# A change to a kernel

A Trainium2 kernel in raw Bass. Each change is traced through the code before it is run; then its result is given, and at the end why.

## The inputs

From the reference program:

~~~python
D_MODEL = 1024
BATCH = 1
SEQ = 256
DEPTH = 1
DEC_BATCH = 8
DEC_SEQ = 1
PAST_LEN = 2048
PAGE_SIZE = 128
N_META = 16
D_POOL = D_MODEL // 2
N_POOL_GROUPS = 4
POOL_GROUP = D_POOL // N_POOL_GROUPS
POOL_WINDOWS = (2, 4, 8, 16)
POOL_BUF = max(POOL_WINDOWS) - 1
D_CONV = D_MODEL // 2
CONV_WIDTH = 3
CONV_BUF = CONV_WIDTH - 1
D_IN_PROJ = D_POOL + 3 * D_CONV + 2 * D_MODEL
N_EXPERTS = 32
TOP_K = 4
D_FF = D_MODEL
SWIGLU_LIMIT = 7.0
SWIGLU_ALPHA = 1.702
MOE_BLOCK = 128
RMS_EPS = 1e-5
kernel_name = 'hybrid_pool_shortconv_moe_step'
_drawn_inputs = setup_inputs
def setup_inputs(seed: int = 0) -> dict:
    key = jax.random.key(seed)
    ks = jax.random.split(key, 24)
    n = jax.random.normal
    f32 = jnp.float32
    return {
        'x_prompt': n(ks[0], (BATCH, SEQ, D_MODEL), f32),
        'x_sample': n(ks[1], (DEC_BATCH, DEC_SEQ, D_MODEL), f32),
        'state_pool': n(ks[2], (DEPTH, DEC_BATCH, POOL_BUF, D_POOL), f32),
        'state_conv': n(ks[3], (DEPTH, DEC_BATCH, CONV_BUF, D_CONV), f32),
        'meta_tokens': n(ks[4], (N_META, D_MODEL), f32),
        'g_mix': 1.0 + 0.01 * n(ks[5], (DEPTH, D_MODEL), f32),
        'w_in': n(ks[6], (DEPTH, D_MODEL, D_IN_PROJ), f32) * D_MODEL ** -0.5,
        'w_pool_grp': n(ks[7], (DEPTH, N_POOL_GROUPS, POOL_GROUP, POOL_GROUP), f32) * POOL_GROUP ** -0.5,
        'pool_scale': 1.0 + 0.02 * n(ks[8], (DEPTH, D_POOL), f32),
        'w_pool_up': n(ks[9], (DEPTH, D_POOL, D_MODEL), f32) * D_POOL ** -0.5,
        'w_conv': n(ks[10], (DEPTH, CONV_WIDTH, D_CONV), f32) * CONV_WIDTH ** -0.5,
        'w_conv_out': n(ks[11], (DEPTH, D_CONV, D_MODEL), f32) * D_CONV ** -0.5,
        'w_o': n(ks[12], (DEPTH, D_MODEL, D_MODEL), f32) * D_MODEL ** -0.5,
        'g_ffn': 1.0 + 0.01 * n(ks[13], (DEPTH, D_MODEL), f32),
        'w_router': n(ks[14], (DEPTH, D_MODEL, N_EXPERTS), f32) * D_MODEL ** -0.5,
        'b_router': 0.01 * n(ks[15], (DEPTH, N_EXPERTS), f32),
        'w_gu': n(ks[16], (DEPTH, N_EXPERTS, D_MODEL, 2 * D_FF), f32) * D_MODEL ** -0.5,
        'b_gu': 0.01 * n(ks[17], (DEPTH, N_EXPERTS, 2 * D_FF), f32),
        'w_down': n(ks[18], (DEPTH, N_EXPERTS, D_FF, D_MODEL), f32) * D_FF ** -0.5,
        'b_down': 0.01 * n(ks[19], (DEPTH, N_EXPERTS, D_MODEL), f32),
        'g_final': 1.0 + 0.01 * n(ks[20], (D_MODEL,), f32),
    }
def setup_inputs(seed=0):
    import zlib
    import numpy as np
    out = dict(_drawn_inputs(seed))
    spreads = {}
    factors = {'b_gu': 8.0, 'b_down': 8.0, 'g_final': 5.868}
    for name, (base, spread) in spreads.items():
        noise = np.random.default_rng([zlib.crc32(name.encode()), seed]).standard_normal(out[name].shape)
        drawn = base * np.exp(spread * noise) if base else spread * noise
        out[name] = __import__('jax').numpy.asarray(drawn.astype(out[name].dtype))
    for name, factor in factors.items():
        out[name] = (out[name] * factor).astype(out[name].dtype)
    return out
~~~

## The kernel

This version passes the check below. Parts that the changes do not touch are left out, as marked.

~~~python
from contextlib import ExitStack
import concourse.bass as bass
from concourse import mybir
ALU = mybir.AluOpType
ACT = mybir.ActivationFunctionType
AXX = mybir.AxisListType.X
F32 = mybir.dt.float32
F32R = mybir.dt.float32r
BF16 = mybir.dt.bfloat16
I32 = mybir.dt.int32
U32 = mybir.dt.uint32
P = 128
D = 1024
KT = D // P
HALF = 512
CH = HALF // P
META, PROMPT, SAMPLE = 16, 256, 8
TOK = PROMPT + SAMPLE
COLS = META + TOK
NT = 3
WINDOWS = (2, 4, 8, 16)
PBUF, CBUF, CW = 15, 2, 3
E, TOPK = 32, 4
SLOTS = 64
ROUNDS = -(-TOK // SLOTS)
# ... lines 26 to 32 left out
WIN_SLOTS = 6
LAST_BANKS = (6, 0, 2)
BIAS_BANKS = (6, 0, 6)
NCHUNK = 32
# ... lines 37 to 48 left out
def build(nc, x_prompt, x_sample, state_pool, state_conv, meta_tokens, g_mix, w_in, w_pool_grp, pool_scale,
          w_pool_up, w_conv, w_conv_out, w_o, g_ffn, w_router, b_router, w_gu, b_gu, w_down, b_down, g_final,
          y_prompt, y_sample, new_pool_prompt, new_conv_prompt, new_pool_sample, new_conv_sample):
    with ExitStack() as ctx:
        def sb(name, shape, dt=F32):
            return ctx.enter_context(nc.sbuf_tensor(name, shape, dt))
        def sem(name):
            return ctx.enter_context(nc.semaphore(name))
        with nc.sbuf_tensor("win_low", [P, WIN_SLOTS, 2 * D], F32R) as win_low, \
                nc.sbuf_tensor("win_high", [P, 2, 2 * D], F32R) as win_high, \
                nc.sbuf_tensor("h_high", [P, KT, COLS], F32R) as h_high, \
                nc.sbuf_tensor("values", [P, 10880 - KT * COLS], F32), \
                nc.sbuf_tensor("cb_high", [P, CH, TOK], F32R) as cb_high, \
                nc.sbuf_tensor("pa_low", [P, CH, TOK], F32R) as pa_low, \
                nc.sbuf_tensor("cb_low", [P, CH, TOK], F32R) as cb_low, \
                nc.sbuf_tensor("between", [P, 14336 - 10880 - 3 * CH * TOK], F32), \
                nc.sbuf_tensor("pa_high", [P, CH, TOK], F32R) as pa_high, \
                nc.sbuf_tensor("end_of_ring", [P, 8 * 2 * D - 14336 - CH * TOK], F32), \
                nc.sbuf_tensor("h_low", [P, KT, COLS], F32R) as h_low, \
                nc.sbuf_tensor("rest_of_half", [P, CH * D - KT * COLS], F32), \
                nc.sbuf_tensor("pool_low", [P, CH, D], F32R) as pool_low:
            pass
        with nc.sbuf_tensor("first_slots", [P, 4, 2 * D], F32), \
                nc.sbuf_tensor("wo_high_1", [P, KT, HALF], F32R) as wo_high_1, \
                nc.sbuf_tensor("wo_low_1", [P, KT, HALF], F32R) as wo_low_1, \
                nc.sbuf_tensor("second_slots", [P, 7, 2 * D], F32), \
                nc.sbuf_tensor("m_low", [P, KT, PROMPT], F32R) as m_low, \
# ... lines 76 to 81 stand in the diff
        with nc.sbuf_tensor("m_high", [P, 7, HALF], F32R) as m_high:
            pass
        XP = sb("XP", [P, 7, D], BF16)
        work = sb("work", [P, 2112])
        table = sb("table", [P, E, 2 * NT])
        bias_gu = sb("bias_gu", [P, E, 2, CH, 2])
        ident = sb("ident", [P, P])
        slot_no = sb("slot_no", [P, 2 * SLOTS])
        pick = sb("pick", [P, NT, SLOTS], BF16)
        first_scale = sb("first_scale", [P, 1])
        pick_twice = sb("pick_twice", [P, NT, 2 * SLOTS])
        XgT = sb("XgT", [P, KT, SLOTS])
        with nc.sbuf_tensor("below", [P, P], F32) as below:
            pass
        with nc.sbuf_tensor("junk", [P, 2 * NT * P], BF16) as junk, \
                nc.sbuf_tensor("before_spread", [P, NT * P], F32) as before_spread:
            pass
        spread = sb("spread", [P, NT, P], F32R)
        spread_last = sb("spread_last", [P, NT, P], F32R)
        slot_gate = sb("slot_gate", [P, 1])
        slot_gate_last = sb("slot_gate_last", [P, 1])
        actT = sb("actT", [P, CH, 2, SLOTS])
        with nc.sbuf_tensor("rest_high", [P, HALF], F32) as rest_high, \
                nc.sbuf_tensor("rest_low", [P, HALF], F32) as rest_low:
            pass
        tail_rows = rest_high
        y_high = sb("y_high", [P, HALF], F32R)
        y_low = sb("y_low", [P, HALF], F32R)
        params = sb("params", [P, 32])
        cur = sb("cur", [P, NT])
        cur_back = sb("cur_back", [P, 2 * NT])
# ... lines 113 to 118 stand in the diff
        poolT = work[:, 0:480].rearrange("p (c b r) -> p c b r", c=CH, r=PBUF)
        convT = work[:, 480:544].rearrange("p (c b r) -> p c b r", c=CH, r=CBUF)
        tails = sb("tails", [P, CH, TAILS])
        u_cols, cv_cols = tails[:, :, 0:PBUF + SAMPLE], tails[:, :, PBUF + SAMPLE:TAILS]
        scr_a = work[:, 1568:1840]
        scr_b = work[:, 1840:2112]
        x2T = work[:, 0:KT * TOK].rearrange("p (k t) -> p k t", t=TOK)
        down_last = gu_ring[:, 0:4, :].rearrange("p s (k n) -> p (s k) n", k=2)
        down_beside = sb("down_beside", [P, 2, D])
        dealt_rows = [down_ring[:, 1, HALF * h:HALF * h + HALF] for h in range(2)]
        g_fin_all = gu_ring[:, 4, 0:D]
        low = gu_ring[:, KT:2 * KT, :].rearrange("p k n -> p (k n)")
        uT = low[:, 2240:3360].rearrange("p (k t) -> p k t", t=COLS)
        cT = low[:, 3360:4480].rearrange("p (k t) -> p k t", t=COLS)
        bT = low[:, 4480:5536].rearrange("p (k t) -> p k t", t=TOK)
        cvT = low[:, 5536:6656].rearrange("p (k t) -> p k t", t=COLS)
# ... lines 135 to 144 left out
        one_rows = [work[32 * h:32 * h + 1, D:D + P] for h in range(2)]
# ... lines 146 to 152 left out
        samp_stage = work[0:SAMPLE, 0:D]
# ... lines 154 to 171 left out
        pick_first = route(1, SLOTS)
# ... lines 173 to 222 left out
        h_rounded = sem("h_rounded")
        h_ready = sem("h_ready")
        win_rounded = sem("win_rounded")
        win_first = sem("win_first")
        win_ready = sem("win_ready")
        z_done = sem("z_done")
# ... lines 229 to 290 left out
        spread_turned = sem("spread_turned")
        spread_ready = sem("spread_ready")
# ... lines 293 to 303 left out
        gu_product = sem("gu_product")
        act_ready = sem("act_ready")
        high_ready = sem("high_ready")
        low_ready = sem("low_ready")
        scattered = sem("scattered")
        added = sem("added")
# ... lines 310 to 315 stand in the diff
        last_row_landed = sem("last_row_landed")
        block = ctx.enter_context(nc.Block())
        def h_pieces(h):
            return [h[:, 4 * q:4 * q + 4, META + P * t:META + P * t + P] for t in range(2) for q in range(2)] + \
                [h[:, :, COLS - SAMPLE:COLS], h[:, :, 0:META]]
        def turned_pieces():
# ... lines 322 to 334 left out
        def _(sp):
# ... lines 336 to 349 left out
            for b in range(NCHUNK // 2):
                if b >= WIN_SLOTS:
                    sp.wait_ge(z_done, 2 * (b - WIN_SLOTS) + 2)
# ... lines 353 to 366 left out
            sp.wait_ge(z_done, 28)
# ... lines 368 to 371 left out
            sp.wait_ge(z_done, 32)
# ... lines 373 to 514 left out
            def down_quarters(i, e, landed):
                for q in range(CH):
                    sp.wait_ge(down_used, 4 * i + (q - 3))
                    sp.dma_start(down_ring[:, 2 * q:2 * q + 2, :], down_rows(e, 2 * q, 2)).then_inc(landed[q], 16)
# ... lines 519 to 537 left out
        def _(pool):
            nc.gpsimd.memset(ident[:], 0.0).then_inc(consts, 1)
            nc.gpsimd.memset(below[:], 1.0).then_inc(consts, 1)
            nc.gpsimd.memset(table[:], -1.0).then_inc(consts, 1)
# ... lines 542 to 544 left out
            nc.gpsimd.memset(table[:, :, NT:2 * NT], 0.0).then_inc(consts, 1)
# ... lines 546 to 549 left out
            nc.gpsimd.tensor_copy(slot_no[:], scr_a.bitcast(I32)[:, 0:2 * SLOTS]).then_inc(consts, 1)
# ... lines 551 to 553 left out
            nc.gpsimd.tensor_copy(first_chunk(win_high[:, 0, :]), first_chunk(gu_ring[:, 0, :])).then_inc(win_first, 1)
            for k in range(KT):
                pool.wait_ge(m_rounded, k + 1)
                nc.gpsimd.tensor_tensor(out=m_low[:, k, :].rearrange("p (t n) -> p t n", t=2),
                                        in0=mT[:, k, :].rearrange("p (t n) -> p t n", t=2),
                                        in1=m_high_of(k).bitcast(F32), op=ALU.subtract).then_inc(m_split, 1)
        @block.scalar
        def _(act):
# ... lines 562 to 577 left out
            def round_half(half):
                act.wait_ge(win_landed[0], 16)
                nc.scalar.activation(by_chunk(win_high[:, 0, :], half), by_chunk(gu_ring[:, 0, :], half),
                                     ACT.Copy).then_inc(win_rounded, 1)
            def round_block(b):
                act.wait_ge(win_landed[b % WIN_SLOTS], 16 * (b // WIN_SLOTS + 1))
                if b >= 2:
                    act.wait_ge(z_done, 2 * (b - 2) + 2)
                nc.scalar.activation(win_high[:, b % 2, :], gu_ring[:, b % WIN_SLOTS, :],
                                     ACT.Copy).then_inc(win_rounded, 1)
            def round_up(half):
                act.wait_ge(up_landed, 16)
                nc.scalar.activation(pool_high[:, 2 * half:2 * half + 2, :], pool_up[:, 2 * half:2 * half + 2, :],
                                     ACT.Copy).then_inc(up_rounded, 1)
            def round_convout(half):
                act.wait_ge(convout_landed[half], 16)
                nc.scalar.activation(conv_high[:, half, :], conv_out[:, half, :], ACT.Copy).then_inc(convout_rounded, 1)
            def keep_z(n):
                if n < 12:
                    dst = (uT, cT[:, :, NEAR:COLS], bT)[n // 4]
                    act.wait_ge(z_done, n + 1)
                    nc.scalar.activation(dst[:, n % 4, :], PS[:, n % 4, 0:COLS - first_column(n)],
                                         ACT.Copy).then_inc(z_kept, 1)
                elif n >= 16:
                    act.wait_ge(z_done, n + 1)
                    nc.scalar.activation(gatesT[:, n - 16, :], PS[:, n % 4, 0:TOK], ACT.Sigmoid).then_inc(z_kept, 1)
            for n, (high, turned) in enumerate(zip(h_pieces(h_high), turned_pieces())):
                act.wait_ge(x_turned, min(n + 1, 5))
                nc.scalar.activation(high, turned, ACT.Copy).then_inc(h_rounded, 1)
# ... lines 607 to 611 left out
            for b in range(NCHUNK // 2):
# ... lines 613 to 618 left out
                if b == 12:
                    round_up(0)
                    act.wait_ge(pa_ready, 4)
                    nc.scalar.activation(pa_high[:], paT, ACT.Copy).then_inc(pa_rounded, 1)
                if b == 13:
                    round_up(1)
                    nc.scalar.activation(cb_high[:], cbT, ACT.Copy).then_inc(cb_rounded, 1)
                if b == 15:
                    round_convout(1)
                if b == 4:
                    act.dma_start(wr[:].rearrange("p (m r) e -> p m r e", r=CH),
                                  w_router[0].rearrange("(m p r) e -> p m r e", p=P, r=CH)).then_inc(late_landed, 16)
                    act.dma_start(br_all[:], b_router.to_broadcast([P, E])).then_inc(late_landed, 16)
# ... lines 632 to 634 left out
            def round_wo(h, j):
                act.wait_ge(wo_landed[h], 16)
                nc.scalar.activation(wo_high[h][:, 4 * j:4 * j + 4, :], wo_half[h][:, 4 * j:4 * j + 4, :],
                                     ACT.Copy).then_inc(wo_rounded, 1)
            def round_m(k):
                act.wait_ge(summed, k + 1)
                nc.scalar.activation(m_high_of(k), mT[:, k, :].rearrange("p (t n) -> p t n", t=2),
                                     ACT.Copy).then_inc(m_rounded, 1)
# ... lines 643 to 654 left out
            for q in range(4):
                nc.scalar.activation(samp_stage[:, 256 * q:256 * q + 256], PS[32 * q:32 * q + SAMPLE, 4, 0:256],
                                     ACT.Copy).then_inc(samp_staged, 1)
# ... lines 658 to 674 left out
            def part(n, t, h):
# ... lines 676 to 680 left out
            def next_part(n, t, h):
# ... lines 682 to 684 left out
                nc.scalar.activation(dst, rests[(t, h)][rows, :], ACT.Copy).then_inc(second_part, 1)
            def keep_turned(n, t, h):
                act.wait_ge(x2_turned, n + 1)
                if t < 2:
                    nc.scalar.activation(x2T[:, CH * h:CH * h + CH, P * t:P * t + P],
                                         PS[:, TURN_BANKS[t][h], :].rearrange("p (k t) -> p k t", k=CH),
                                         ACT.Copy).then_inc(x2_kept, 1)
                else:
                    nc.scalar.activation(x2T[:, :, 2 * P:TOK],
                                         PS[:, 4, 0:KT * SAMPLE].rearrange("p (k t) -> p k t", k=KT),
                                         ACT.Copy).then_inc(x2_kept, 1)
# ... lines 696 to 705 left out
            for h in range(2):
                part(h, 2, h)
# ... lines 708 to 711 left out
            part(2, 0, 0)
            part(3, 0, 1)
# ... lines 714 to 722 left out
            def deal(h):
                nc.scalar.activation(dealt_rows[h].rearrange("t (r p) -> t r p", r=CH),
                                     Y[:, 1, HALF * h:HALF * h + HALF].rearrange("t (p r) -> t r p", r=CH),
                                     ACT.Copy).then_inc(rows_dealt, 1)
# ... lines 727 to 734 left out
            for h in range(2):
                part(4 + h, 1, h)
            for h in range(2):
                act.wait_ge(first_rest, 5 + h)
                next_part(4 + h, 1, h)
            act.wait_ge(shifted, 1)
            nc.scalar.activation(ex, ex, ACT.Exp).then_inc(exped, 1)
            def back(i, way=spread, gate=slot_gate, bank=4):
                act.wait_ge(spread_turned, i + 1)
# ... lines 744 to 752 stand in the diff
                nc.scalar.activation(sig, hgu[:, 0:HALF], ACT.Sigmoid, scale=ALPHA).then_inc(sig_ready, 1)
            def keep_gate(i, first, before=0):
                if not first:
                    sigmoid(before)
                act.wait_ge(gu_used, 8 * i + 8)
                if not first:
                    act.wait_ge(act_ready, before + 1)
                nc.scalar.activation(hgu[:, 0:HALF], PS[:, 0, :], ACT.Copy).then_inc(gate_kept, 1)
                if not first:
                    back(before)
            def item(i, before):
                keep_gate(i, False, before)
                high(before)
            act.wait_ge(tails_turned, 1)
            act.wait_ge(third_part, 6)
            nc.scalar.activation(tail_rows[0:TAILS, :], PS[0:TAILS, 3, :], ACT.Copy).then_inc(tails_kept, 1)
# ... lines 769 to 777 left out
            for t in range(NT):
                cols = P if t < 2 else SAMPLE
                for h in range(2):
                    nc.scalar.activation(GT[t][h][:, 0:cols], PS[0:E, 4, P * t:P * t + cols], ACT.Copy).then_inc(gt_kept, 1)
            act.wait_ge(stored, 16 * 6)
            item(1, 0)
            act.wait_ge(more_ready, 1)
            more = act.value_load(more_sb[0:1, 0:1], min_val=0, max_val=ROUNDS - 1)
            with act.Fori(0, more * E + (E - 3)) as m:
# ... lines 787 to 803 stand in the diff
        @block.tensor
        def _(pe):
            mm = nc.tensor.matmul
            pe.wait_ge(dve, 1)
            for _ in range(6):
                mm(PS[:, 2, :], XP[:, 6, 0:P], XP[:, 6, 0:HALF], start=True, stop=True)
            pe.wait_ge(gmix_landed, 32)
            pe.wait_ge(dve, 3)
            for h in range(2):
                last = mm(PS[:, h, :], one_rows[h], g_mix_rows[h], start=True, stop=True)
            last.then_inc(gmix_spread, 1)
            pe.wait_ge(consts, 8)
            def warm(n):
                for _ in range(n):
                    mm(PS[:, 2, 0:P], ident[:], ident[:], start=True, stop=True)
            warm(WARM[0])
            for t in range(NT):
                pe.wait_ge(normed, 1 + t)
                rows = P if t < 2 else SAMPLE + META
                for k in range(KT):
                    out = PS[:, 4 + 2 * t + k // 4, P * (k % 4):P * (k % 4) + P] if t < 2 else \
                        PS[:, 3, rows * k:rows * k + rows]
                    last = nc.tensor.transpose(out, XN1[0:rows, t, P * k:P * k + P], ident[0:rows, 0:rows])
# ... lines 827 to 829 left out
            def turn_small_rows():
                pe.wait_ge(rows_landed, 144)
                nc.tensor.transpose(PS[:, 4, 8:24], param_rows, ident[0:16, 0:16])
                by_r = gffn_rows.rearrange("m (p r) -> m r p", r=CH)
                for q in range(CH):
                    last = nc.tensor.transpose(PS[:, 4, 24:32].rearrange("p (m r) -> p r m", r=CH)[:, q, :], by_r[:, q, :],
                                               ident[0:2, 0:2])
                last.then_inc(rows_turned, 1)
                for j in range(CH):
                    last = nc.tensor.transpose(PS[:, 5, P * j:P * j + P],
                                               bgu_rows.rearrange("e (p j) -> e j p", j=CH)[:, j, :], ident[:])
                last.then_inc(rows_turned, 1)
                n = SAMPLE * PBUF
                for c in range(CH):
                    last = nc.tensor.transpose(PS[:, 6, n * c:n * c + n], pool_rows[:, P * c:P * c + P], ident[0:n, 0:n])
                last.then_inc(rows_turned, 1)
                n = SAMPLE * CBUF
# ... lines 847 to 853 stand in the diff
                    turn_small_rows()
                if n >= 4:
                    z_evacuated(pe, n - 4)
                w_high, w_low = (part.rearrange("p (k n) -> p k n", k=KT)
                                 for part in (win_high[:, b % 2, :], win_low[:, b % WIN_SLOTS, :]))
                parts = ((w_high, h_high), (w_high, h_low), (w_low, h_high))
                def product(k, part, first, final):
# ... lines 861 to 878 stand in the diff
                    pe.wait_ge(pm_ready, 4)
                    pe.wait_ge(grp_landed, 16)
                    for g in range(CH):
                        mm(PS[:, 4 + g, 0:TOK], grp[:, g, :], pmT[:, g, :], start=True, stop=True
                           ).then_inc(grp_done, 1)
            def branch(n, m, of, weights, values):
                parts = tuple(zip(weights, values))
                for k in range(CH):
                    for part, (w, x) in enumerate(parts):
                        last = mm(PS[:, 4 + n % 4, 0:TOK], of(w, k, m), x[:, k, :],
                                  start=(k == 0 and part == 0), stop=(k == CH - 1 and part == 2))
# ... lines 890 to 908 left out
            def out_highs(t, h, ks=range(KT)):
                for k in ks:
                    pe.wait_ge(wo_rounded, 2 * h + k // 4 + 1)
                    pe.wait_ge(m_rounded, k + 1)
                    mm(PS[:, 2 * t + h, :], m_high_of(k)[:, t, :], wo_high[h][:, k, :], start=(k == 0), stop=False)
                    pe.wait_ge(m_split, k + 1)
                    last = mm(PS[:, 2 * t + h, :], m_low[:, k, P * t:P * t + P], wo_high[h][:, k, :],
                              start=False, stop=False)
                return last
            def out_lows(t, h, ks=range(KT)):
                for k in ks:
                    pe.wait_ge(wo_split, 2 * h + k // 4 + 1)
                    last = mm(PS[:, 2 * t + h, :], m_high_of(k)[:, t, :], wo_low[h][:, k, :], start=False,
# ... lines 922 to 928 left out
            def turn_samples():
                for k in range(KT):
                    last = nc.tensor.transpose(PS[:, 4, SAMPLE * k:SAMPLE * k + SAMPLE], by_row(SAMPLE, 2, k),
                                               ident[0:SAMPLE, 0:SAMPLE])
                last.then_inc(x2_turned, 1)
            def turn_rows(t, h):
                for k in range(CH):
                    last = nc.tensor.transpose(PS[:, TURN_BANKS[t][h], P * k:P * k + P], by_row(P, t, CH * h + k),
                                               ident[:])
# ... lines 938 to 1025 left out
            for k in range(KT):
                pe.wait_ge(rows_dealt, k // CH + 1)
                last = mm(first_rows(k), dealt_rows[k // CH][:, P * (k % CH):P * (k % CH) + P], pick_first,
# ... lines 1029 to 1031 left out
            def turn_gates():
                pe.wait_ge(mask_ready, 4)
                for t in range(NT):
                    rows = P if t < 2 else SAMPLE
                    last = nc.tensor.transpose(PS[0:E, 4, P * t:P * t + rows], G[0:rows, t, :], ident[0:rows, 0:rows])
# ... lines 1037 to 1041 left out
            def scatter_part(t, way, part, first):
                for h in range(2):
                    rows = slice(SLOTS * h, SLOTS * h + SLOTS)
                    last = mm(PS[:, LAST_BANKS[t] + h, :], way[rows, t, :], part[rows, :], start=first, stop=not first)
                return last
            def scatter(t):
                halves = [(h, slice(SLOTS * h, SLOTS * h + SLOTS)) for h in range(2)]
                for h, rows in halves:
                    mm(PS[:, 6 + h, :], spread[rows, t, :], y_high[rows, :], start=True, stop=False)
                for h, rows in halves:
                    last = mm(PS[:, 6 + h, :], spread[rows, t, :], y_low[rows, :], start=False, stop=True)
                last.then_inc(scattered, 1)
            def bias_products(t):
                for h in range(2):
                    last = mm(PS[:, BIAS_BANKS[t] + h, :], GT[t][h],
# ... lines 1057 to 1063 left out
            def gate_up(i, u, landed, two_before, between=None):
                by_halves = type(i) is int and i == 0
                pe.wait_ge(*((first_half_ready, 1) if by_halves else (xg_ready, i + 1)))
                for k in range(KT):
                    if by_halves and k == CH:
                        pe.wait_ge(xg_ready, 1)
                    if between:
                        pe.wait_ge(last_rows[k], 16)
                    elif k % 2 == 0:
                        by_row = 16 if k == 0 and u == 0 and two_before is not None else 0
                        pe.wait_ge(gu_landed[CH * u + k // 2], landed + by_row)
                    w = gu_ring[:, KT * u + k, :]
                    for b in range(2):
                        for h in range(2):
                            last = mm(PS[SLOTS * h:SLOTS * h + SLOTS, b, :], XgT[:, k, :],
                                      w[:, D * b + HALF * h:D * b + HALF * h + HALF],
                                      start=(k == 0), stop=(k == KT - 1))
                    last.then_inc(gu_used, 1)
# ... lines 1082 to 1088 stand in the diff
                    nc.tensor.transpose(PS[:, bank, P * t:P * t + P], pick_twice[:, t, :], ident[:])
                for t in range(NT):
                    last = mm(PS[:, bank, NT * P:NT * P + 1], pick_twice[:, t, :], cur_back[:, NT + t:NT + t + 1],
                              start=(t == 0), stop=(t == NT - 1))
                last.then_inc(spread_turned, 1)
            def down(i, beside=False, quarters=None):
                pe.wait_ge(spread_ready, 2 * i + 2)
# ... lines 1096 to 1104 left out
            def down_row(f, weights, acts, bank):
                for h in range(2):
                    last = mm(PS[SLOTS * h:SLOTS * h + SLOTS, bank, :], acts[:, f % 4, f // 4, :],
# ... lines 1108 to 1110 left out
            def turn(i):
                pe.wait_ge(gate_kept, i + 1)
                by_j = hgu.rearrange("s (b p j) -> s b j p", b=2, j=CH)
                for j in range(CH):
                    last = nc.tensor.transpose(PS[:, 2, P * j:P * j + P], by_j[:, 0, j, :], ident[:])
                last.then_inc(gate_turned, 1)
                pe.wait_ge(up_kept, i + 1)
                for j in range(CH):
                    last = nc.tensor.transpose(PS[:, 3, P * j:P * j + P], by_j[:, 1, j, :], ident[:])
                last.then_inc(up_turned, 1)
            def item(i, u, landed, before=None, two_before=None, biases=False, quarters=None):
                gate_up(i, u, landed, two_before)
                if before is not None:
                    way_back(before)
# ... lines 1125 to 1136 left out
                if before is not None:
                    down(before, beside=(type(before) is int and before == 0), quarters=quarters)
                turn(i)
            gate_up(0, 0, 32, None)
# ... lines 1141 to 1149 left out
            more = pe.value_load(more_sb[0:1, 0:1], min_val=0, max_val=ROUNDS - 1)
            with pe.Fori(0, more * (E // 2) + (E // 2 - 2)) as pair:
                item(2 * pair + 2, 0, 16 * pair + 48, 2 * pair + 1, 2 * pair)
                item(2 * pair + 3, 1, 16 * pair + 48, 2 * pair + 2, 2 * pair + 1)
            def from_end(n):
                return more * E + (E - n)
# ... lines 1156 to 1163 stand in the diff
                    turn(last)
                if f % 2 == 0:
                    pe.wait_ge(before_landed[f // 2], 16)
                down_row(f, down_ring, actT[:], 4)
            pe.wait_ge(act_ready, last + 1)
            for f in range(KT):
# ... lines 1170 to 1174 left out
                if f in (1, 3, 5):
# ... lines 1176 to 1179 left out
                    scatter_part(t, spread_last, y_high, True)
                    scatter_part(t, spread_last, y_low, False).then_inc(scattered, 1)
            pe.wait_ge(high_ready, last + 1)
            for t in range(NT):
                pe.wait_ge(added, more * (3 * E) + (3 * (E - 2) + t + 2))
                scatter_part(t, spread, y_high, True)
            pe.wait_ge(low_ready, last + 1)
            for t in range(NT):
                scatter_part(t, spread, y_low, False).then_inc(scattered, 1)
        @block.vector
        def _(v):
            tt, ts, stt = nc.vector.tensor_tensor, nc.vector.tensor_scalar, nc.vector.scalar_tensor_tensor
            count = [0]
            def step(ins):
                count[0] += 1
                ins.then_inc(dve, 1)
                v.wait_ge(dve, count[0])
            def mark(ins):
                count[0] += 1
                ins.then_inc(dve, 1)
            def done():
                v.wait_ge(dve, count[0])
            mark(nc.vector.memset(XP[:, 6, :], 0.0))
            for h in range(2):
                mark(nc.vector.memset(one_rows[h], 1.0))
            mark(nc.vector.memset(stat[:], 1.0))
            mark(nc.vector.memset(eps[:], EPS))
# ... lines 1207 to 1218 left out
            done()
# ... lines 1220 to 1229 left out
            def low_half(half):
                v.wait_ge(win_rounded if half else win_first, 1)
                tt(by_chunk(win_low[:, 0, :], half), by_chunk(gu_ring[:, 0, :], half),
                   by_chunk(win_high[:, 0, :], half).bitcast(F32), ALU.subtract).then_inc(win_ready, 1)
            def low_block(b):
                v.wait_ge(win_rounded, b + 1)
                tt(win_low[:, b % WIN_SLOTS, :], gu_ring[:, b % WIN_SLOTS, :],
                   win_high[:, b % 2, :].bitcast(F32), ALU.subtract).then_inc(win_ready, 1)
            for n, (turned, high, rest) in enumerate(zip(turned_pieces(), h_pieces(h_high), h_pieces(h_low))):
                v.wait_ge(h_rounded, n + 1 if n < 4 else 6)
                tt(rest, turned, high.bitcast(F32), ALU.subtract).then_inc(h_ready, 1)
# ... lines 1241 to 1253 left out
            def pooling(g, w):
# ... lines 1255 to 1264 left out
                stt(pmT[:, g, PROMPT:TOK], scr_a[:, 0:SAMPLE], 1.0 / w, uT[:, g, end:COLS], ALU.mult,
                    ALU.subtract).then_inc(pm_ready, 1)
                v.wait_ge(pm_ready, g + 1)
            def gated_value(c):
                v.wait_ge(z_done, 13 + c)
                tt(cvT[:, c, NEAR:COLS], PS[:, c, 0:COLS - NEAR], cT[:, c, NEAR:COLS], ALU.mult).then_inc(cv_done, 1)
            def convolution(c):
# ... lines 1272 to 1281 left out
                tt(cbT[:, c, :], scr_a[:, 0:TOK], bT[:, c, :], ALU.mult).then_inc(cb_ready, 1)
                v.wait_ge(cb_ready, c + 1)
            for b in range(NCHUNK // 2):
# ... lines 1285 to 1296 left out
                if b == 7:
                    v.wait_ge(cv_done, 4)
                    nc.vector.tensor_copy(u_cols, uT[:, :, COLS - SAMPLE - PBUF:COLS]).then_inc(tails_aside, 1)
                    nc.vector.tensor_copy(cv_cols, cvT[:, :, COLS - SAMPLE - CBUF:COLS]).then_inc(tails_aside, 1)
# ... lines 1301 to 1308 left out
                if b == 13:
                    v.wait_ge(pa_rounded, 1)
                    tt(pa_low[:], paT, pa_high[:].bitcast(F32), ALU.subtract).then_inc(pa_split, 1)
                    up_rest(1)
                    v.wait_ge(cb_rounded, 1)
                    tt(cb_low[:], cbT, cb_high[:].bitcast(F32), ALU.subtract).then_inc(cb_split, 1)
            v.wait_ge(z_kept, 28)
            for m in range(KT):
                v.wait_ge(pooled, m + 1)
                tt(gatesT[:, m, :], PS[:, 4 + m % 4, 0:TOK], gatesT[:, m, :], ALU.mult).then_inc(gated, 1)
                if m in (1, 3):
                    convout_rest(m // 2)
            for m in range(KT):
# ... lines 1322 to 1324 left out
                tt(mT[:, m, :], gatesT[:, m, 0:PROMPT], scr_a[:, 0:PROMPT], ALU.add).then_inc(summed, 1)
                tt(mT_samp[:, m, :], gatesT[:, m, PROMPT:TOK], scr_a[:, PROMPT:TOK], ALU.add).then_inc(mixed, 1)
# ... lines 1327 to 1338 left out
            tt(wr[:], wr[:], g_ffn_cols.unsqueeze(2).to_broadcast([P, KT, E]), ALU.mult).then_inc(wr_ready, 1)
# ... lines 1340 to 1346 left out
            def residual(t, h):
                if t < 2:
                    v.wait_ge(wo_done, 2 * h + t + 2)
                    cols = slice(HALF * h, HALF * h + HALF)
                    tt(Y[:, t, cols], PS[:, 2 * t + h, :], Y[:, t, cols], ALU.add).then_inc(resid, 1)
                else:
                    v.wait_ge(samp_staged, 4)
                    tt(Y[0:SAMPLE, 2, :], samp_stage, Y[0:SAMPLE, 2, :], ALU.add).then_inc(resid, 1)
            def half_mean(n, t):
                rows = slice(0, P if t < 2 else SAMPLE)
                v.wait_ge(squared, NT + (1, 3, 4)[n])
                ts(stat[rows, 1, t:t + 1], stat[rows, 0, t:t + 1], 1.0 / D, EPS, ALU.mult, ALU.add).then_inc(meaned, 1)
# ... lines 1359 to 1370 left out
            def keep_third(n, t, h):
# ... lines 1372 to 1375 left out
                if t < 2:
                    tt(XP[:, 4 + t, cols], rests[(t, h)], XP[:, 2 + t, cols], ALU.subtract).then_inc(third_part, 1)
                else:
# ... lines 1379 to 1381 left out
                    tt(XP[PARTS_AT[2]:PARTS_AT[2] + SAMPLE, 6, cols], rests[(t, h)][rows, :], samp_second[:],
                       ALU.subtract).then_inc(third_part, 1)
# ... lines 1384 to 1439 left out
            tt(first_scale[:], mask_small[:, 1, 0:1], stat[:, 3, 1:2], ALU.mult).then_inc(scale_ready, 1)
            v.wait_ge(scale_ready, 1)
            v.wait_ge(ranks, 3)
            stt(pick_first, slot_no[:, 0:SLOTS], PS[:, RANK_BANKS[1], E:E + 1],
                first_scale[:].to_broadcast([P, SLOTS]), ALU.is_equal, ALU.mult).then_inc(pick_ready, 1)
            def keep_gathered(count):
                v.wait_ge(gathered, count)
                tt(XgT[:], PS[:, 5, :].rearrange("p (k s) -> p k s", k=KT),
                   g_ffn_cols.unsqueeze(2).to_broadcast([P, KT, SLOTS]), ALU.mult).then_inc(xg_ready, 1)
            tt(ex, logits[:, :, 0:E], sought[:, :, 0:1].to_broadcast([P, NT, E]), ALU.subtract).then_inc(shifted, 1)
            keep_rest(4, 1, 0)
            keep_rest(5, 1, 1)
            for h, (wait, signal) in enumerate(((first_gathered, first_half_ready), (gathered, xg_ready))):
                ks = slice(CH * h, CH * h + CH)
                v.wait_ge(wait, 1)
                tt(XgT[:, ks, :], PS[:, FIRST_BANKS[h], 0:CH * SLOTS].rearrange("p (k s) -> p k s", k=CH),
                   g_ffn_cols[:, ks].unsqueeze(2).to_broadcast([P, CH, SLOTS]), ALU.mult).then_inc(signal, 1)
# ... lines 1457 to 1462 left out
            def make_pick(i):
# ... lines 1464 to 1466 left out
                tt(pick[:], slot_no[:, 0:SLOTS].unsqueeze(1).to_broadcast([P, NT, SLOTS]),
                   cur[:].unsqueeze(2).to_broadcast([P, NT, SLOTS]), ALU.is_equal).then_inc(pick_ready, 1)
            def make_twice(i):
                nc.vector.tensor_copy(cur_back[:], of_expert(i)).then_inc(back_ready, 1)
                v.wait_ge(back_ready, 2 * i + 1)
                ts(of_expert(i)[:, 0:NT], cur_back[:, 0:NT], -1.0 * SLOTS, None, ALU.add).then_inc(back_ready, 1)
                v.wait_ge(back_ready, 2 * i + 2)
                tt(pick_twice[:], slot_no[:].unsqueeze(1).to_broadcast([P, NT, 2 * SLOTS]),
                   cur_back[:, 0:NT].unsqueeze(2).to_broadcast([P, NT, 2 * SLOTS]), ALU.is_equal
                   ).then_inc(twice_ready, 1)
# ... lines 1477 to 1484 left out
            tt(G, ex, exs.unsqueeze(2).to_broadcast([P, NT, E]), ALU.mult).then_inc(mask_ready, 1)
# ... lines 1486 to 1499 left out
            def add_rows(i, t, bank=6):
                rows = slice(0, P if t < 2 else SAMPLE)
                v.wait_ge(scattered, 3 * i + (t + 1))
                tt(Y[rows, t, :].rearrange("p (h n) -> p h n", h=2), PS[rows, bank:bank + 2, :],
                   Y[rows, t, :].rearrange("p (h n) -> p h n", h=2), ALU.add).then_inc(added, 1)
            def add_bias(t):
                rows = slice(0, P if t < 2 else SAMPLE)
                v.wait_ge(bias_done, t + 1)
                tt(Y[rows, t, :].rearrange("p (h n) -> p h n", h=2), PS[rows, BIAS_BANKS[t]:BIAS_BANKS[t] + 2, :],
                   Y[rows, t, :].rearrange("p (h n) -> p h n", h=2), ALU.add).then_inc(bias_added, 1)
            gate, up = hgu[:, 0:HALF], hgu[:, HALF:2 * HALF]
            def biased(b, e):
                bias = bias_gu[:, e, b, :, :].rearrange("p j h -> p (j h)") if type(e) is int else \
                    bias_gu[:, bass.ds(e, 1), b, :, :].rearrange("p a j h -> p (a j h)")
                tt(hgu[:, HALF * b:HALF * b + HALF].rearrange("p (c s) -> p c s", s=SLOTS),
                   PS[:, 2 + b, :].rearrange("p (c s) -> p c s", s=SLOTS),
                   bias.unsqueeze(2).to_broadcast([P, 8, SLOTS]), ALU.add).then_inc((g_biased, u_biased)[b], 1)
            def swiglu(i, e, acts=actT[:]):
# ... lines 1518 to 1521 left out
                ts(gate, gate, LIMIT, None, ALU.min).then_inc(g_ready, 1)
# ... lines 1523 to 1527 left out
                stt(up, up, 1.0, gate, ALU.add, ALU.mult).then_inc(gu_product, 1)
                v.wait_ge(gu_product, i + 1)
                v.wait_ge(sig_ready, i + 1)
                tt(acts.rearrange("p j h s -> p (j h s)"), up, sig, ALU.mult).then_inc(act_ready, 1)
            def low_part(i, gate=slot_gate, bank=4):
                v.wait_ge(high_ready, i + 1)
                stt(y_low[:], PS[:, bank, :], gate[:], y_high[:].bitcast(F32), ALU.mult,
                    ALU.subtract).then_inc(low_ready, 1)
            def keep_up(i, before=None):
                v.wait_ge(gu_used, 8 * i + 8)
                if before is not None:
                    v.wait_ge(act_ready, before + 1)
                nc.vector.tensor_copy(up, PS[:, 1, :]).then_inc(up_kept, 1)
            def item(i, after, before=None, e_before=0, two_before=None, biases=False):
                if before is not None:
                    swiglu(before, e_before)
                    make_twice(before)
                if two_before is not None:
                    for t in range(NT):
                        add_rows(two_before, t)
                if after is not None and (type(after) is not int or after > 1):
# ... lines 1549 to 1553 left out
                if after is not None:
                    keep_gathered(after + 1)
                if biases:
                    add_bias(2)
                if after is not None and before is not None:
                    low_part(before)
            item(0, 1)
            item(1, 2, 0, biases=True)
# ... lines 1562 to 1574 stand in the diff
            for t in range(NT):
                add_rows(before, t, LAST_BANKS[t])
            low_part(last, slot_gate, 5)
            for t in range(NT):
                add_rows(last, t, LAST_BANKS[t])
            v.wait_ge(gfin_landed, 16)
# ... lines 1581 to 1590 left out
_OUTS = [((1, PROMPT, D), 'float32'), ((SAMPLE, 1, D), 'float32'), ((1, 1, PBUF, HALF), 'float32'),
# ... lines 1592 to 1609 left out
~~~

## The check

Each version is built for the chip and then run in the instruction-level simulator with its race detector on. The run must end, and the outputs must be finite and agree with the reference within bounds. A version can fail by a data race, a semaphore race, a deadlock, NaN or inf, wrong values, a read of memory that it has not written, or a refusal by the build. The simulator fills memory that was never written with NaN and refuses most reads of bytes that still belong to an earlier tile. The race detector takes semaphore waits and drains, with what follows from them, as order. Queue order serves between TensorE's matmuls and transposes, except in the row-tile case below; on another engine it does not order a compute instruction's write after an earlier compute instruction's read, whatever the distance. It also counts as data races, when nothing orders them, two engines on one PSUM bank and 32-partition quadrant, reads included; two matmuls from different row tiles of one tiling mode into one bank and quadrant; and two Pool instructions in which different Q7 cores both read or both write the same 16 partitions, the cores being counted from each operand's start partition. A wait on an engine's compute instruction covers its earlier compute instructions. Most reads of SBUF or PSUM bytes last written under another tensor's name are refused, padding included.

## Change 1, to the kernel above

~~~diff
--- before.py
+++ after.py
@@ -76,6 +76,12 @@
                 nc.sbuf_tensor("wo_low_0", [P, KT, HALF], F32R) as wo_low_0, \
                 nc.sbuf_tensor("wo_high_0", [P, KT, HALF], F32R) as wo_high_0:
             pass
+        with nc.sbuf_tensor("until_late", [P, 7 * 2 * D + D], F32), \
+                nc.sbuf_tensor("late_picks", [P, 2, NT, P], BF16) as late_picks, \
+                nc.sbuf_tensor("late_columns", [P, 2, NT, P + 3], BF16) as late_columns, \
+                nc.sbuf_tensor("late_rests", [P, 2, 2, NT], F32) as late_rests, \
+                nc.sbuf_tensor("late_sums", [P, 2, NT], F32) as late_sums:
+            pass
         gu_ring = sb("gu_ring", [P, 2 * KT, 2 * D])
         down_ring = sb("down_ring", [P, KT, D])
         Y = sb("Y", [P, NT, D])
@@ -113,6 +119,8 @@
         stat = sb("stat", [P, 4, NT])
         more_sb = sb("more_sb", [P, 1], I32)
         PS = ctx.enter_context(nc.psum_tensor("PS", [P, 8, HALF], F32))
+        def late_block(bank):
+            return PS[:, bank, 0:NT * (P + 3)].rearrange("p (t n) -> p t n", n=P + 3)
         hgu = work[:, 0:1024]
         sig = work[:, 1024:1536]
         act_last = work[:, HALF:2 * HALF].rearrange("p (j h s) -> p j h s", j=CH, h=2)
@@ -310,6 +318,8 @@
         last_landed = [sem(f"last_landed{q}") for q in range(CH)]
         gfin_landed = sem("gfin_landed")
         fin = sem("fin")
+        late_picked = sem("late_picked")
+        late_gates = sem("late_gates")
         last_rows = [sem(f"last_rows{k}") for k in range(KT)]
         two_before_landed = [sem(f"two_before_landed{q}") for q in range(CH)]
         before_landed = [sem(f"before_landed{q}") for q in range(CH)]
@@ -744,9 +754,12 @@
                 nc.scalar.activation(way[:].rearrange("p t s -> p (t s)"), PS[:, bank, 0:NT * P],
                                      ACT.Copy).then_inc(spread_ready, 1)
                 nc.scalar.activation(gate[:], PS[:, bank, NT * P:NT * P + 1], ACT.Copy).then_inc(spread_ready, 1)
-            def high(i, gate=slot_gate, bank=4):
+            def late_back(i, way, bank):
+                act.wait_ge(spread_turned, i + 1)
+                nc.scalar.activation(way[:], late_block(bank)[:, :, 3:P + 3], ACT.Copy).then_inc(spread_ready, 1)
+            def high(i, gate=slot_gate, bank=4, kept=None):
                 act.wait_ge(down_used, 4 * i + 4)
-                act.wait_ge(spread_ready, 2 * i + 2)
+                act.wait_ge(spread_ready, kept if kept is not None else 2 * i + 2)
                 nc.scalar.activation(y_high[:], PS[:, bank, :], ACT.Copy, scale=gate[:]).then_inc(high_ready, 1)
             def sigmoid(i):
                 act.wait_ge(g_ready, i + 1)
@@ -787,17 +800,19 @@
                 item(m + 2, m + 1)
             last, before = more * E + (E - 1), more * E + (E - 2)
             sigmoid(before)
-            back(before, spread_last, slot_gate_last)
+            late_back(before, spread_last, 4)
             act.wait_ge(scattered, more * (3 * E) + 3 * (E - 2))
-            back(last, spread, slot_gate, 5)
+            late_back(last, spread, 5)
             act.wait_ge(gu_used, more * (8 * E) + 8 * E)
             act.wait_ge(act_ready, before + 1)
             nc.scalar.activation(hgu[:, 0:HALF], PS[:, 0, :], ACT.Copy).then_inc(gate_kept, 1)
             sigmoid(last)
             nc.scalar.preload_act_table(ACT.Sqrt)
-            high(before, slot_gate_last)
+            act.wait_ge(late_gates, 1)
+            high(before, slot_gate_last, kept=2 * before + 1)
             act.wait_ge(scattered, more * (3 * E) + 3 * (E - 1))
-            high(last, slot_gate, 5)
+            act.wait_ge(late_gates, 2)
+            high(last, slot_gate, 5, kept=2 * before + 2)
             for t in range(NT):
                 act.wait_ge(added, more * (3 * E) + (3 * (E - 1) + t + 2))
                 root(t, t, gu_ring[0:P if t < 2 else SAMPLE, 5 + t, 0:D])
@@ -847,7 +862,25 @@
                 for c in range(CH):
                     last = nc.tensor.transpose(PS[:, 7, n * c:n * c + n], conv_rows[:, P * c:P * c + P], ident[0:n, 0:n])
                 last.then_inc(rows_turned, 1)
-            for n in range(NCHUNK):
+            def first_block(n, part):
+                w, h = ((win_high[:, 0, :], h_high), (win_high[:, 0, :], h_low), (win_low[:, 0, :], h_high))[part]
+                for k in range(KT):
+                    last = mm(PS[:, n, 0:COLS], w.rearrange("p (k n) -> p k n", k=KT)[:, k, P * n:P * n + P], h[:, k, :],
+                              start=(k == 0 and part == 0), stop=(k == KT - 1 and part == 2))
+                return last
+            pe.wait_ge(win_first, 1)
+            pe.wait_ge(h_rounded, 6)
+            first_block(0, 0)
+            pe.wait_ge(win_rounded, 1)
+            first_block(1, 0)
+            pe.wait_ge(h_ready, 6)
+            first_block(0, 1)
+            pe.wait_ge(win_ready, 1)
+            first_block(0, 2).then_inc(z_done, 1)
+            first_block(1, 1)
+            pe.wait_ge(win_ready, 2)
+            first_block(1, 2).then_inc(z_done, 1)
+            for n in range(2, NCHUNK):
                 lo = first_column(n)
                 b = n // 2
                 if n == 4:
@@ -861,18 +894,10 @@
                     w, h = parts[part]
                     return mm(PS[:, n % 4, 0:COLS - lo], w[:, k, P * (n % 2):P * (n % 2) + P], h[:, k, lo:COLS],
                               start=first, stop=final)
-                if n < 2:
+                pe.wait_ge(win_ready, b + 2)
+                for k in range(KT):
                     for part in range(3):
-                        pe.wait_ge(*((win_rounded if n else win_first, 1), (h_ready, 6), (win_ready, n + 1))[part])
-                        if part == 0:
-                            pe.wait_ge(h_rounded, 6)
-                        for k in range(KT):
-                            last = product(k, part, k == 0 and part == 0, k == KT - 1 and part == 2)
-                else:
-                    pe.wait_ge(win_ready, b + 2)
-                    for k in range(KT):
-                        for part in range(3):
-                            last = product(k, part, k == 0 and part == 0, k == KT - 1 and part == 2)
+                        last = product(k, part, k == 0 and part == 0, k == KT - 1 and part == 2)
                 last.then_inc(z_done, 1)
                 if n == 23:
                     pe.wait_ge(rows_kept, 5)
@@ -1082,7 +1107,12 @@
                     if two_before is not None and k in (2, 4, 6):
                         scatter_item(two_before, k // 2 - 1)
                     if between and k in between:
-                        way_back(*between[k])
+                        late_way_back(*between[k])
+            def late_way_back(x, bank):
+                pe.wait_ge(late_picked, 1)
+                for t in range(NT):
+                    last = mm(late_block(bank)[:, t, :], late_picks[:, x, t, :], late_columns[:, x, t, :], start=True, stop=True)
+                last.then_inc(spread_turned, 1)
             def way_back(i, bank=4):
                 pe.wait_ge(twice_ready, i + 1)
                 for t in range(NT):
@@ -1156,8 +1186,9 @@
             last, before, two_before = from_end(1), from_end(2), from_end(3)
             landed = more * (8 * E) + (8 * E + 16)
             item(before, 0, landed, two_before, from_end(4), quarters=two_before_landed)
-            gate_up(last, 1, landed, two_before, between={3: (before,), 5: (last, 5)})
-            pe.wait_ge(spread_ready, 2 * last + 2)
+            gate_up(last, 1, landed, two_before, between={3: (0, 4), 5: (1, 5)})
+            pe.wait_ge(spread_ready, 2 * before + 2)
+            pe.wait_ge(late_gates, 2)
             pe.wait_ge(act_ready, before + 1)
             for f in range(KT):
                 if f == 2:
@@ -1562,13 +1593,29 @@
             with v.Fori(0, more * E + (E - 3)) as m:
                 item(m + 2, m + 3, m + 1, (m + 1) % E, m)
             last, before, two_before = more * E + (E - 1), more * E + (E - 2), more * E + (E - 3)
+            def pick_late():
+                gates = table[:, E - 2:E, NT:2 * NT]
+                mark(nc.vector.tensor_copy(late_columns[:, :, :, 0], gates))
+                for x in range(2):
+                    mark(tt(late_picks[:, x, :, :], slot_no[:].unsqueeze(1).to_broadcast([P, NT, 2 * SLOTS]),
+                            table[:, E - 2 + x, 0:NT].unsqueeze(2).to_broadcast([P, NT, 2 * SLOTS]), ALU.is_equal))
+                for x in range(2):
+                    mark(nc.vector.tensor_copy(late_columns[:, x, :, 3:P + 3], ident[:].unsqueeze(1).to_broadcast([P, NT, P])))
+                done()
+                step(tt(late_rests[:, 0, :, :], gates, late_columns[:, :, :, 0], ALU.subtract))
+                step(nc.vector.tensor_copy(late_columns[:, :, :, 1], late_rests[:, 0, :, :]))
+                step(tt(late_rests[:, 1, :, :], late_rests[:, 0, :, :], late_columns[:, :, :, 1], ALU.subtract))
+                nc.vector.tensor_copy(late_columns[:, :, :, 2], late_rests[:, 1, :, :]).then_inc(late_picked, 1)
+            def gate_late(x, i, gate, bank):
+                v.wait_ge(spread_ready, 2 * before + (1 + x))
+                step(nc.vector.tensor_reduce(late_sums[:, x, :], late_block(bank)[:, :, 0:3], AXX, ALU.add))
+                nc.vector.tensor_reduce(gate[:], late_sums[:, x, :], AXX, ALU.add).then_inc(late_gates, 1)
+            pick_late()
             swiglu(before, E - 2)
-            make_twice(before)
-            add_rows(two_before, 0)
-            v.wait_ge(spread_turned, before + 1)
-            make_twice(last)
-            for t in range(1, NT):
+            for t in range(NT):
                 add_rows(two_before, t)
+            gate_late(0, before, slot_gate_last, 4)
+            gate_late(1, last, slot_gate, 5)
             keep_up(last, before)
             swiglu(last, E - 1, act_last)
             low_part(before, slot_gate_last)
~~~

### Trace

1. Hunks in order.
   - Overlay block at the base of `gu_ring`: `until_late`, `late_picks`, `late_columns`, `late_rests`, `late_sums`.
   - `late_block(bank)`: 3 × 131 fp32 columns of one bank.
   - Semaphores `late_picked`, `late_gates`.
   - ScalarE: `late_back` gives one `spread_ready` instead of two; `high` takes `kept`; the tail calls and waits change.
   - TensorE: chunks 0 and 1 are unrolled as `first_block`, interleaved over banks 0 and 1.
   - TensorE: `late_way_back` on banks 4 and 5 replaces `way_back` in `gate_up(last)`; the tail waits become `spread_ready` 2·before+2 and `late_gates` 2.
   - VectorE: `pick_late` and `gate_late` replace the last two `make_twice` calls and the `spread_turned` wait.

2. Overlay bytes. `until_late` is 15·1024·4 = 61440 B, which is slots 0 to 6 and the lower half of slot 7. The new tensors take 1536 + 1572 + 48 + 24 = 3180 B, inside the 4096 B upper half of slot 7. Later printed users are `down_last` (slots 0 to 3), `g_fin_all` (slot 4, lower half) and `root` on `gu_ring[..., 5 + t, 0:D]`, whose last is the lower half of slot 7. `gate_up(last, 1, ...)` reads slots 8 to 15. None meets the late bytes. The sync queue's last loads are left out.

3. Is slot 7 still being read when `pick_late` writes it? VectorE's loop ends with `item(before, last, before-1, ...)`, whose last instruction is `low_part(before-1)`, waiting on `high_ready`. ScalarE's `high(before-1)` waits `down_used, 4 * i + 4`, and TensorE runs that `down` after `gate_up(before)` in its own item. So the reads of slot 7, and the DMA that filled it, precede. But low_part is an earlier VectorE instruction, and only its wait is needed; the wait blocks the queue. Ordered.

4. First chunks. Does `0:COLS` match `first_column(n)`? `keep_z` copies `0:COLS - first_column(n)` into `uT`, which has COLS columns, for n < 4; so it is 0. The parts match `parts`: high/high, high/low, low/high. Bank 0 starts at (0,0), k=0 and stops at (0,2), k=7; bank 1 likewise. The start flags clear only their own bank, so interleaving leaves the sums alone. The waits are `win_first` 1 and `h_rounded` 6, then `win_rounded` 1 before the second column half, `h_ready` 6 before `h_low`, `win_ready` 1 and 2 before each half of `win_low`. `z_done` reaches 1 after (0,2) and 2 after (1,2), as before.

5. Could `win_rounded` 1 now be waiting for `z_done` 1? The printed `round_half` waits only for `win_landed[0]`; its call site is in lines 607 to 611, left out. `round_block` needs `z_done` only for b ≥ 2. The g_mix product in bank 1 was consumed for the normalized rows, and TensorE has waited `normed` 3 before its transposes. The reading lines are left out, but nothing printed opposes this.

6. Data of `pick_late`. In round `more` the loop's last `make_twice` is for before-1, so the entries of experts E-2 and E-1 have had 64 subtracted `more` times, exactly the pre-decrement value that `cur_back` would have held. Removing the last decrement harms no later printed reader. `late_picks` holds 0 or 1, exact in bf16. Column 0 is bf16(g), column 1 is bf16(g − c0), column 2 the rest: three 8-bit significands carry the 24 bits. Columns 3 to 130 are the identity. Every element of the moving operand is therefore written under its own name.

7. Same-engine order there: three kinds of `mark`, then `done()`, then each dependent instruction is a `step`. The final copy increments `late_picked`, and a wait on it covers the earlier ones. `count[0]` is a Python number; does the Fori body increment `dve`? All printed body instructions use their own semaphores indexed by i, so the static count holds there.

8. Product. lhsT `late_picks[:, x, t, :]` is [128 tokens, 128 slots], rhs [128, 131], out [128, 131]. Output columns 3 on give the pick transposed, which is the old spread matrix. Columns 0 to 2 give the gate pieces of the slot's token. 393 fp32 columns fit in 512. Each t starts its own group; the PSUM page of the Trainium skill says the start flag clears bits of the bank and not data, and no group accumulates later. Rows 8 on of t = 2 have gate 0 from the memsets, so they add zero to the gate.

9. Banks 4 and 5 before the writes. Bank 4 was last read by `high(before-1)` and `low_part(before-1)`, bank 5 by `keep_gathered(last + 1)`. All VectorE reads precede `late_picked`, and the ScalarE one precedes through `high_ready`. TensorE waits `late_picked` 1 at k = 3.

10. Banks 4 and 5 after. ScalarE's `late_back` reads bank 4 and raises `spread_ready` to 2·before+1; `gate_late(0)` waits that value. Bank 5 is read by ScalarE, then at 2·before+2 by VectorE. So the two engines never read a bank together. TensorE's `down_row` products wait `late_gates` 2, covering both VectorE reads. The VectorE reduction has one PSUM input, fp32 output, and reduces [P,3,3] to [P,3], then [P,3] to [P,1]; the step between them closes the read of `late_sums`. At most one token fills a slot, so the sum is the gate.

11. Counts. Before the tail `spread_ready` is 2·before from the ordinary `back` calls, up to before−1. With E = 32 and more = 0: before = 30, so 60, 61, 62. `high(before)` waits 61, `high(last)` 62; the old 2·last+2 = 64 is no longer waited for in printed code. `spread_turned` reaches 31 and 32, matching `i + 1`. `twice_ready` stops at 30; the last printed waiter is `way_back(29)`.

12. Deadlock question. TensorE in `gate_up(last)`: k=2 scatters t0, k=3 needs `late_picked`, k=4 scatters t1, k=5 is bank 5, k=6 scatters t2. VectorE has `pick_late` first, then `swiglu(before)`, which needs TensorE's `turn(before)` (already issued) and ScalarE's `sigmoid(before)` (issued before `late_back`). It then adds t0, t1, t2, releasing the scatters. ScalarE waits `scattered` 3·before = 90 before `late_back(last)`; `gate_late(1)` waits for that after all three adds. TensorE then gets `late_gates` 2. `keep_up(last)` needs only `gu_used`, reached at k=7, and ScalarE's gate copy feeds `turn(last)` at f = 2. No cycle.

13. Gate tiles. `slot_gate` was read by `low_part(before-1)` on VectorE; its rewrite follows the waits of `pick_late`'s steps, which cover that earlier instruction, and ScalarE's reader was ordered by `high_ready`. The readers afterwards: `high` waits `late_gates` 1 or 2, and `low_part` waits `high_ready`, which follows. `spread` is rewritten after `scattered` 90; TensorE reads both spreads after `spread_ready` 62.

14. Weighing. No fault was found. The riskiest new access is `late_columns` in live ring bytes, closed by `act.wait_ge(down_used, 4 * i + 4)` through `high_ready`. Remaining doubt lies in the lines left out: late users of slot 7, the call of `round_half`, and any `dve` increment in the loops. The forecast is a pass.

Verdict before the run: it passes the check (chance of passing: 87 in 100).

### Result

The version passed the check. It also gave the right result on a Trainium2 chip.

## Why change 1 passed

A near version failed with a data race:

~~~text
PsumBankConflict: PSUM bank conflict (core 0): DVE READ(PS) and the earlier Activation READ(PS) both use PSUM bank 4, partitions 0-31, and nothing orders them: the earlier instruction is Activation instruction #281 and engine DVE is only synchronized with Activation instructions through #280.
Prior Instruction I-1203 : ACT Activation wait:S[spread_turned]>=R[Activation_tmp_1198] out=[dt.float32r@spread_last_set:[[384, 128], [1, 384]]] in=[dt.float32@PS_set+2051:[[4096, 128], [131, 3], [1, 128]], 0, 1, 0] func=ActivationFunctionType.Copy  update:S[spread_ready]++1
[cut]
~~~

From that version to this one (the hunks that bear on the fault; 2 others are left out):

~~~diff
--- before.py
+++ after.py
@@ -1598,5 +1608,5 @@
                 nc.vector.tensor_copy(late_columns[:, :, :, 2], late_rests[:, 1, :, :]).then_inc(late_picked, 1)
             def gate_late(x, i, gate, bank):
-                v.wait_ge(spread_turned, i + 1)
+                v.wait_ge(spread_ready, 2 * before + (1 + x))
                 step(nc.vector.tensor_reduce(late_sums[:, x, :], late_block(bank)[:, :, 0:3], AXX, ALU.add))
                 nc.vector.tensor_reduce(gate[:], late_sums[:, x, :], AXX, ALU.add).then_inc(late_gates, 1)
~~~

The easiest place to break is PSUM banks 4 and 5 in the tail. After each `late_way_back`, two engines read the same block: ScalarE through `late_back` (`late_block(bank)[:, :, 3:P + 3]`), VectorE through `gate_late` (columns 0:3). Disjoint columns do not help. The task's checker and the PSUM page of the Trainium skill both count two engines on one bank and quadrant as a conflict, read against read included.

This version waits `v.wait_ge(spread_ready, 2 * before + (1 + x))`. Ordinary `back` calls leave `spread_ready` at 2·before, and `late_back` adds one per bank. Each VectorE read therefore starts only after ScalarE's copy of that bank. TensorE waits for `late_gates` 2 before reusing the banks.

The near version waited `v.wait_ge(spread_turned, i + 1)`, the same event that releases ScalarE. Its message names the pair's ScalarE side exactly: I-1203 writes `spread_last`, reads PS from element 2051 (bank 4, column 3) with steps 131 and 1, and updates `spread_ready`. DVE was synchronized only through Activation #280, one short of #281. The DVE instruction is not printed in full; it is likely the first reduction of `gate_late(0, ...)`. Bank 5 had the same pattern; the cut message shows no report on it. The two other hunks between the versions are not printed; the heading says only that they do not bear on the fault.

The trace in hindsight. Step 10 decided it: ScalarE's copy raises `spread_ready` and VectorE waits for that value, 61 and then 62 with `more` = 0. Step 11's recount holds: 30 ordinary `back` calls give 60. Step 12 slips where it says that `keep_up(last)` needs only `gu_used`: `keep_up(last, before)` also waits for `act_ready` at before+1. VectorE's own earlier `swiglu(before)` supplies that, so its conclusion stands. Step 14 ranked the `late_columns` bytes as riskiest, while the near version broke at the bank that step 10 had closed. Step 2 left the sync queue's late loads open, step 3 relies on `down_used` increments that are not printed, step 5 on the call of `round_half`, and step 7 on unseen loop lines. The pass settles these for the simulator; the chip run separately gave the right result.

To carry over. When a change makes a second engine read a PSUM bank that another engine also reads, check that its wait is on the first reader's completion, not on the TensorE write that releases both, even if the columns are disjoint.
